# A change to a kernel

A Trainium2 kernel in raw Bass. Each change is traced through the code before it is run; then its result is given, and at the end why.

## The inputs

From the reference program:

~~~python
D_MODEL = 1024
BATCH = 1
SEQ = 512
DEPTH = 1
DEC_BATCH = 8
DEC_SEQ = 8
PAST_LEN = 2048
PAGE_SIZE = 128
HEAD_DIM = 64
D_ATTN = D_MODEL // 2
N_HEADS = D_ATTN // HEAD_DIM
N_KV_HEADS = N_HEADS // 4
GQA_GROUP = N_HEADS // N_KV_HEADS
KV_DIM = N_KV_HEADS * HEAD_DIM
N_BRANCH = 3
CMP_LEN = 32
CMP_STRIDE = 16
CMP_HIDDEN = HEAD_DIM
SEL_BLOCK = 64
N_SEL = 16
WINDOW = 512
ROT_DIM = HEAD_DIM // 4
ROPE_THETA = 500000.0
D_CONV = D_MODEL - D_ATTN
CONV_W = 3
D_MIX = D_ATTN + D_CONV
D_FF = ((8 * D_MODEL + 3 * 256 - 1) // (3 * 256)) * 256
N_IN = D_ATTN + 2 * N_BRANCH * KV_DIM + N_BRANCH * N_HEADS + 3 * D_CONV
Q_BLOCK = 64
EPS = 1e-6
NEG_INF = -1e30
SEL_BONUS = 1e3
kernel_name = 'hymba_nsa_shortconv_adaln_step'
~~~

The reference program's inputs, by name, type and shape:

~~~text
x_prompt: float32 [1, 512, 1024]
x_sample: float32 [8, 8, 1024]
cache_k_cmp: float32 [1, 160, 128, 2, 64]
cache_v_cmp: float32 [1, 160, 128, 2, 64]
cache_k_slc: float32 [1, 160, 128, 2, 64]
cache_v_slc: float32 [1, 160, 128, 2, 64]
state_k_win: float32 [1, 8, 512, 2, 64]
state_v_win: float32 [1, 8, 512, 2, 64]
state_conv: float32 [1, 8, 2, 512]
page_table: int32 [8, 16]
c_prompt: float32 [1, 1024]
c_sample: float32 [8, 1024]
w_ada: float32 [1, 1024, 6144]
b_ada: float32 [1, 6144]
ln1_g: float32 [1, 1024]
w_in: float32 [1, 1024, 2840]
q_norm_g: float32 [1, 64]
k_norm_g: float32 [1, 3, 64]
pe_cmp: float32 [1, 32, 64]
w_ck1: float32 [1, 2048, 64]
w_ck2: float32 [1, 64, 64]
w_cv1: float32 [1, 2048, 64]
w_cv2: float32 [1, 64, 64]
w_conv: float32 [1, 3, 512]
attn_out_g: float32 [1, 512]
conv_out_g: float32 [1, 512]
w_o: float32 [1, 1024, 1024]
ln2_g: float32 [1, 1024]
w_gu: float32 [1, 1024, 5632]
w_down: float32 [1, 2816, 1024]
~~~

## The kernel

This version passes the check below. Parts that the changes do not touch are left out, as marked.

~~~python
from contextlib import ExitStack
import concourse.bass as bass
import numpy as np
from concourse import mybir
ALU = mybir.AluOpType
ACT = mybir.ActivationFunctionType
AX = mybir.AxisListType.X
F32 = mybir.dt.float32
F32R = mybir.dt.float32r
I32 = mybir.dt.int32
U32 = mybir.dt.uint32
D = 1024
SEQ, NB, NQ = 512, 8, 8
TS = NB * NQ
TOK = SEQ + TS
HALF = TOK // 2
HD, NH, NKV, G = 64, 8, 2, 4
# ... lines 18 to 20 left out
PCH = SEQ // 16
PNC = PCH - 1
# ... lines 23 to 27 left out
NEG = -1e30
QS = HD ** -0.5
WR = 4
CR = 4
TM = [128, 128, 128, 128, TS]
TQ, TKC, TVC, TKS, TVS, TKW, TVW, TG, TEND = 0, 512, 640, 768, 896, 1024, 1152, 1280, 1304
# ... lines 34 to 49 stand in the diff
    c[:, C_ID:C_ID + 128] = np.eye(128)
    inv = np.float32(500000.0) ** (-np.arange(8, dtype=np.float32) * np.float32(2.0) / np.float32(16))
    def cs(pos):
        ang = pos.astype(np.float32)[:, None] * inv[None, :]
        return np.concatenate([np.cos(ang), np.sin(ang)], 1)
    for t in range(5):
        c[:, C_ROPE + 16 * t:C_ROPE + 16 * t + 16] = cs(t * 128 + p if t < 4 else PAST + p % NQ)
    c[:, C_ROPEC:C_ROPEC + 16] = cs(p * 16 + 31)
    c[:, C_CAUS + 384:C_CAUS + 512] = np.where(p[None, :] <= p[:, None], 0, NEG)
    n = np.arange(PNC)
    for t in range(4):
        ok = n[None, :] * 16 + 31 <= (t * 128 + p)[:, None]
        c[:, C_CMB + PNC * t:C_CMB + PNC * (t + 1)] = np.where(ok, 0, NEG)
# ... lines 63 to 77 left out
def plan_banks():
    start, ring, wide, low_ring, extra = [], [], [], [], []
# ... lines 80 to 118 left out
    for gp in range(4):
        more = gp < 3
        ring += [("S", gp, 0)] + turned(gp, 2) + [("S", gp, 1)]
        ring += [("cS", gp + 1)] * more
        ring += turned(gp, 3) + [("S", gp, 2)] + turned(gp, 4) + [("S", gp, 3)]
        ring += [("cPT", gp + 1)] * more
        ring += [("S", gp, 4), ("Sn", gp)]
        if more:
            ring.append(("imp", gp + 1))
            wide.append(("cO", gp + 1))
        ring += [("PT", gp, i) for i in range(6)]
        if more:
# ... lines 131 to 157 stand in the diff
        if t == 5:
            ring += [("gu", 0, x, 0) for x in range(2)]
        if t:
            ring += [("hT", t - 1, h) for h in range(2)]
    for i, h in GU_ORDER[1:]:
        ring += [("gu", i, x, h) for x in range(2)]
    ring += [("dn", n, t) for n in range(2) for t in range(5)]
    at, used = {}, [0] * 8
    for keys, banks in ((start, (0, 1, 2, 3, 4, 5, 7)), ([("ada", 0)], (6,)), ([("cmp", 15)], (7,)),
                        ([("in", n, t) for n in range(3) for t in range(5)], range(8)),
                        (ring[:pairs], (0, 1, 2, 3, 4, 5)), (ring[pairs:before], (0, 1, 2, 3, 4)),
                        (low_ring, (0, 1, 2, 3, 4)), (extra, (5,)),
                        (ring[before:], (0, 1, 2, 3, 4, 5)), (wide, (6, 7))):
# ... lines 171 to 184 left out
def decoder_kernel(nc, a, o):
# ... lines 186 to 188 left out
    with ExitStack() as ctx:
# ... lines 190 to 201 left out
        cst = sb("cst", C_END)
# ... lines 203 to 207 left out
        ppT = [hbuf[:, c:c + 512].rearrange("p (k n) -> p k n", k=4) for c in (0, 512, 3072, 3584)]
        ppTc = hbuf[0:PNC, 1024:2048].rearrange("p (h n) -> p h n", h=8)
        proj = sb("proj", 5 * TEND)
        pj = proj[:, :].rearrange("p (t n) -> p t n", t=5)
# ... lines 212 to 225 left out
        otmp, sqo = late[:, 1536:2048], late[:, 2048:2560]
# ... lines 227 to 229 left out
        oT = uT
# ... lines 231 to 239 left out
        vT = vTt.rearrange("p (f n) -> p f n", f=4)
# ... lines 241 to 247 left out
        vcm = att[:, 6016:7168].rearrange("p (b n) -> p b n", b=9)
# ... lines 249 to 256 left out
        psb = [late[:, 2688:3200], late[:, 3200:3712], hbuf[:, 2048:2560], hbuf[:, 2560:3072], hbuf[:, 4096:4608]]
        psb += [winb[:, 512 * i:512 * i + 512] for i in range(3)]
        ssr = late[:, 3712:4224]
        w2 = sb("w2", 128, parts=64)
        colT = sb("colT", 52)
        cT = sb("cT", 256)
        stT = sb("stT", 64)
        modt = sb("modt", 288)
        mod = modt[:, :].rearrange("p (l x k b) -> p l x k b", l=2, x=2, k=8)
        gains = sb("gains", 256)
        ulast = sb("ulast", 72)
# ... lines 268 to 273 stand in the diff
        imps = sb("imps", NC1)
        slv = late[0:64, 2304:2816]
        half = slv[:, 0:2 * NC].rearrange("p (k n) -> p k n", k=2)
        slu = slv[:, 256:256 + 2 * NC].rearrange("p (k n) -> p k n", k=2)
        orows = uvT[:, 0:4 * 192]
# ... lines 279 to 282 left out
        pct = sb("pct", 8 * PNC)
        pcp = pct[:, :].rearrange("p (h n) -> p h n", h=8)
        epst = sb("epst", 1)
        ident = cst[:, C_ID:C_ID + 128]
# ... lines 287 to 299 left out
        qP = [z[:, t] for z in [pairs_at(f"qP{i}", tile, c0, 2048)[:, :].rearrange("p (t y g n) -> p t y g n", t=2, y=2, g=4)
                                for i, (tile, c0) in enumerate(((mem, 4 * TOK + 2048), (arena, 0)))] for t in range(2)]
        kP = [pairs_at(f"kP{y}", tile, c0, 1024)[:, :].rearrange("p (x n) -> p x n", x=2)
# ... lines 303 to 329 left out
        def ps(key):
            return bank[at[key][0]]
        def want_free(eng, key):
            b, n = at[key]
            if n:
                eng.wait_ge(bank_free[b], n)
        def want_filled(eng, key):
            b, n = at[key]
            eng.wait_ge(bank_filled[b], n + 1)
        def want_emptied(eng, key):
            b, n = at[key]
            eng.wait_ge(bank_free[b], n + 1)
        def fills(ins, key):
            ins.then_inc(bank_filled[at[key][0]], 1)
        def frees(ins, key):
            ins.then_inc(bank_free[at[key][0]], 1)
# ... lines 346 to 348 left out
        def weights(pe, key):
            i = chunk_of[key]
            pe.wait_ge(w_loaded[i % WR], sum(loads_of(j) for j in range(i % WR, i + 1, WR)))
            return wch[:, i % WR]
# ... lines 353 to 405 left out
        def job_acts(j):
            kc = (j - NFT) % 6
            nk = 4 if kc < 5 else NFT - 20
            raw = actT[:, 4 * kc:4 * kc + nk]
            if j % 2 == 0:
                return [[raw, hhi[:, 0:nk], hhi[:, 4:4 + nk]]]
            z = hlo_at[0][3]
            parts = [[raw[:, 0:2], z[:, 0:2], hlo_at[1][3]]]
# ... lines 414 to 419 stand in the diff
                              ).then_inc(first_pages_loaded if b < 2 else pages_loaded, 16)
        block = ctx.enter_context(nc.Block())
        @block.sync
        def _(sp):
            pages_load(sp, (1,))
            sp.dma_start(crow[0:1, :], a["c_prompt"]).then_inc(c_loaded, 16)
            sp.dma_start(crow[1:9, :], a["c_sample"]).then_inc(c_loaded, 16)
            def load(i):
                if i >= WR:
                    (kind, n, kh), last = chunks[i - WR]
# ... lines 430 to 474 left out
                src, c0 = a[{"in": "w_in", "cv": "w_in", "wo": "w_o", "dn": "w_down"}[kind]], 512 * n
# ... lines 476 to 484 left out
            def bias(piece):
# ... lines 486 to 490 left out
            for t in range(5):
# ... lines 492 to 495 left out
                sp.dma_start(xs[0:TM[t], t, :], tok_rows("x_prompt", "x_sample", t)).then_inc(x_loaded[t], 16)
# ... lines 497 to 502 left out
            def store(dst, src):
                sp.dma_start(dst, src).then_inc(stored, 16)
# ... lines 505 to 507 left out
            for c0, name in ((TKC, "p_k_cmp"), (TVC, "p_v_cmp")):
                sp.dma_start(out_rows(name), pj[:, 0:4, c0:c0 + 128]).then_inc(kvc_stored, 16)
# ... lines 510 to 552 left out
            for t in range(5):
                sp.dma_start(xin[t][0:TM[t], :], tok_rows("x_prompt", "x_sample", t)).then_inc(xin_loaded, 16)
# ... lines 555 to 564 left out
        def _(pool):
# ... lines 566 to 572 left out
            def constants_load():
                pool.dma_start(cst[:, C_ROPE:C_END], a["consts"][:, C_ROPE:C_END]).then_inc(consts_loaded, 16)
# ... lines 575 to 604 left out
            def gates_load(l):
                for y in range(2):
                    at0, cols = (2 * l + y) * 32 * 512, slice(512 * y, 512 * y + 512)
                    pool.dma_start(gbc[:, 0, cols], bass.AP(g_rows.tensor, at0, [[0, 128], [1, 512]])).then_inc(gates_in, 16)
                    pool.dma_start(gbc[0:TS, 1, cols], bass.AP(g_rows.tensor, at0 + 512, [[512, NB], [0, NQ], [1, 512]])
# ... lines 610 to 624 stand in the diff
                pool.wait_ge(h_high, t + 1)
                cols = slice(128 * t, 128 * t + 128)
                for k0, n, z, zl in hlo_at[1:]:
                    ins = low(pool, zl[:, :, cols], z[:, :, cols], hhi[:, k0:k0 + n, cols])
                ins.then_inc(h_low2, 1)
# ... lines 630 to 636 left out
        def spread_chunks(copy, u, i, n):
# ... lines 638 to 643 left out
        def _(act):
# ... lines 645 to 650 left out
            act.dma_start(cst[:, 0:C_ROPE], a["consts"][:, 0:C_ROPE]).then_inc(ident_loaded, 16)
# ... lines 652 to 654 left out
            for name, n in (("ln1_g", 8), ("ln2_g", 8), ("attn_out_g", 4), ("conv_out_g", 4)):
                dst, src = rowb[r0:r0 + n, :], a[name].rearrange("l (k p) -> (l k) p", p=128)
                if name == "attn_out_g":
                    dst = dst.rearrange("g (k d) -> g k d", k=NKV)
                    src = a[name].rearrange("l (k g d) -> (l g) k d", k=NKV, g=G)
                act.dma_start(dst, src).then_inc(gains_loaded, 16)
# ... lines 661 to 678 left out
            def hidden(u):
# ... lines 680 to 683 left out
                act.activation(slu[:, :, 0:m], half[:, :, 0:m], ACT.Silu, bias=pebt[:, x:x + 1]).then_inc(silu_ready, 1)
            def first_hidden(k):
                act.wait_ge(h1_mod, min(k + 1, 4))
                high(act.copy, h1hi[k], hT[:, k]).then_inc(h1_hi, 1)
# ... lines 688 to 700 left out
            for u in range(16):
# ... lines 702 to 710 left out
                if u == 6:
                    act.wait_ge(x_square, 5)
                    act.activation(small[:, 8:13], small[:, 0:5], ACT.Sqrt, bias=epst[:, 0:1], scale=1.0 / D).then_inc(x_root, 1)
# ... lines 714 to 725 left out
                if u == 14:
# ... lines 727 to 729 left out
                    for k in range(4, 8):
                        link(act.activation(hT[:, k, 0:SEQ], hT[:, k, 0:SEQ], ACT.Identity, bias=mod[:, 0, 1, k, 0:1],
                                            scale=mod[:, 0, 0, k, 0:1]))
# ... lines 733 to 738 left out
            for n in (0, 2):
# ... lines 740 to 743 left out
                for t in range(5):
                    want_filled(act, ("in", n, t))
                    dst, src = pj[0:TM[t], t, 512 * n:512 * n + w], ps(("in", n, t))[0:TM[t], 0:w]
                    if n == 0:
                        dst = dst.rearrange("p (g k d) -> p g k d", g=4, k=2)
                        src = src.rearrange("p (k g d) -> p g k d", k=2, g=4)
# ... lines 750 to 767 left out
            def cmp_exp(gp):
                want_emptied(act, ("cS", gp))
                act.activation(csb, csb, ACT.Exp, bias=small[:, 100:101], scale=-1.0, accum_out=small[:, 101:102]).then_inc(c_exp, 1)
# ... lines 771 to 781 left out
            for m in range(4):
                act.wait_ge(y_ready, m + 1)
                act.activation(hcT[:, m, :], vT[:, m, :], ACT.Square).then_inc(y_square, 1)
# ... lines 785 to 788 left out
                if m == 1:
# ... lines 790 to 795 left out
                    act.activation(gat[0:TS, 96:120], pj[0:TS, 4, TG:TEND], ACT.Exp, scale=-1.0).then_inc(gate_exp, 1)
# ... lines 797 to 808 left out
            def cmp_prob(t):
                act.wait_ge(p_in, t + 1)
                act.activation(pct[:, :], pct[:, :], ACT.Exp, scale=QS).then_inc(p_exp, 1)
# ... lines 812 to 819 left out
            high(act.copy, kcP[:, 0, 0:PNC], kcT[8][:, 0:PNC]).then_inc(kp_high, 1)
            for h in range(2):
                want_filled(act, ("yss", h))
                frees(act.activation(yrs[:, HALF * h:HALF * h + HALF], ps(("yss", h))[:, 0:HALF], ACT.Sqrt,
                                     bias=epst[:, 0:1], scale=1.0 / 512), ("yss", h))
            for gp in range(4):
# ... lines 826 to 834 left out
                act.activation(ssb, ssb, ACT.Exp, bias=small[:, 112:113], scale=-1.0, accum_out=small[:, 114:115]).then_inc(s_exp, 1)
                act.activation(wsb, wsb, ACT.Exp, bias=small[:, 113:114], scale=-1.0, accum_out=small[:, 115:116]).then_inc(s_exp, 1)
                for i in (0, 2, 4):
                    want_filled(act, ("PT", gp, i))
                    dst = pTw if i == 4 else pT[:, 4 * i:4 * i + 4, :]
                    frees(act.copy(dst, ps(("PT", gp, i))[:, :].rearrange("p (s n) -> p s n", s=4)), ("PT", gp, i))
# ... lines 841 to 844 left out
            def queries_high(t):
                want_filled(act, ("qP", t))
                high(act.copy, qP[t][:, 0], ps(("qP", t))[:, :].rearrange("p (g n) -> p g n", g=4)).then_inc(qp_high, 1)
            for x in range(2):
                want_filled(act, ("kP", x))
                high(act.copy, kP[0][:, x], ps(("kP", x))[:, :]).then_inc(kp_high, 1)
            queries_high(0)
            cmp_prob(0)
# ... lines 853 to 893 stand in the diff
            def second_half(t):
                want_filled(act, ("hT", t, 1))
                cols = slice(128 * t, 128 * t + 128)
                for k in range(4, 8):
                    ins = act.activation(hraw[k][:, cols], ps(("hT", t, 1))[:, 128 * (k - 4):128 * (k - 3)],
                                         ACT.Identity, bias=mod[:, 1, 1, k, 0:1], scale=mod[:, 1, 0, k, 0:1])
                frees(ins, ("hT", t, 1))
                want_emptied(act, ("hT", t, 1))
                for k0, n, z, _ in hlo_at[1:]:
                    ins = high(act.copy, hhi[:, k0:k0 + n, cols], z[:, :, cols])
# ... lines 904 to 928 left out
            for t in range(6):
                if t < 5:
# ... lines 931 to 936 left out
                    act.activation(small[0:TM[t], 24 + t:25 + t], small[0:TM[t], 16 + t:17 + t], ACT.Sqrt,
                                   bias=epst[0:TM[t], 0:1], scale=1.0 / D).then_inc(x1_root, 1)
# ... lines 939 to 958 left out
        def _(dve):
# ... lines 960 to 974 left out
            def indices(b0, b1):
                dve.scalar_tensor_tensor(idx[:, b0:b1], pti[:, b0:b1], 8.0, cst[:, C_P8:C_P8 + 1].to_broadcast([128, b1 - b0]),
                                         ALU.mult, ALU.add).then_inc(idx_ready, 1)
# ... lines 978 to 984 left out
            def mod_cols(l):
# ... lines 986 to 988 left out
                scale, shift = (mod[:, l, x].rearrange("p (m c) b -> p m c b", m=2) for x in range(2))
# ... lines 990 to 1005 left out
            def first_modulated():
# ... lines 1007 to 1013 left out
                dve.tensor_copy(small[:, 249:250], sv[:, 0, 0, 0:1]).then_inc(h1_sample, 1)
                for k in range(4):
                    dve.tensor_scalar(hT[:, k, 0:SEQ], hT[:, k, 0:SEQ], mod[:, 0, 0, k, 0:1], mod[:, 0, 1, k, 0:1],
                                      ALU.mult, ALU.add).then_inc(h1_mod, 1)
# ... lines 1018 to 1103 left out
            def norm_sum(i):
# ... lines 1105 to 1107 left out
                dve.tensor_reduce(hss[0:P, NORM_COL[i]:NORM_COL[i] + n], q, AX, ALU.add).then_inc(nrm_square, 1)
# ... lines 1109 to 1113 left out
            def norm_apply(i):
# ... lines 1115 to 1132 left out
                dve.tensor_tensor(x2, r[2], r[3], ALU.add).then_inc(nrm_done, 1)
# ... lines 1134 to 1177 left out
            def cmp_probs(gp):
                dve.wait_ge(c_exp, gp + 1)
                link(dve.reciprocal(small[:, 102:103], small[:, 101:102]))
                dve.tensor_scalar(csb, csb, small[:, 102:103], None, ALU.mult).then_inc(c_prob, 1)
# ... lines 1182 to 1220 left out
            for m in range(4):
# ... lines 1222 to 1227 left out
                dve.tensor_copy(small[:, 250:251], vT[:, m, 0:1]).then_inc(y_ready, 1)
# ... lines 1229 to 1275 left out
            def cmp_shifted(t):
                if t:
                    want_filled(dve, ("pcPT", t - 1, 1))
                mb = cst[:, C_CMB + PNC * t:C_CMB + PNC * (t + 1)].unsqueeze(1).to_broadcast([128, 4, PNC])
                for k in range(NKV):
                    key = ("pcS", t, k)
                    want_filled(dve, key)
                    frees(dve.tensor_tensor(pcp[:, 4 * k:4 * k + 4, :],
                                            ps(key)[:, 0:128].rearrange("p (h n) -> p h n", h=4)[:, :, 0:PNC], mb, ALU.add), key)
                    want_emptied(dve, key)
                link(dve.tensor_reduce(small[:, 160:168], pcp, AX, ALU.max))
                dve.tensor_tensor(pcp, pcp, small[:, 160:168].unsqueeze(2).to_broadcast([128, 8, PNC]), ALU.subtract
                                  ).then_inc(p_in, 1)
            def cmp_normed(t):
                dve.wait_ge(p_exp, t + 1)
                m01 = cst[:, C_CM01 + PNC * t:C_CM01 + PNC * (t + 1)].unsqueeze(1).to_broadcast([128, 8, PNC])
                link(dve.tensor_tensor(pcp, pcp, m01, ALU.mult))
                link(dve.tensor_reduce(small[:, 160:168], pcp, AX, ALU.add))
                link(dve.tensor_scalar(small[:, 160:168], small[:, 160:168], 1e-30, None, ALU.max))
                link(dve.reciprocal(small[:, 160:168], small[:, 160:168]))
                link(dve.tensor_tensor(small[:, 160:168], small[:, 160:168], gate[:, t, :, 0], ALU.mult))
                dve.tensor_tensor(pcp, pcp, small[:, 160:168].unsqueeze(2).to_broadcast([128, 8, PNC]), ALU.mult
                                  ).then_inc(p_prob, 1)
            def keys_low():
                dve.wait_ge(kp_high, 1)
                low(dve, kcP[:, 1, 0:PNC], kcT[8][:, 0:PNC], kcP[:, 0, 0:PNC]).then_inc(kp_low, 1)
                for x in range(2):
                    dve.wait_ge(kp_high, x + 2)
                    frees(low(dve, kP[1][:, x], ps(("kP", x))[:, :], kP[0][:, x]), ("kP", x))
            def queries_low(t):
                dve.wait_ge(qp_high, t + 1)
                frees(low(dve, qP[t][:, 1], ps(("qP", t))[:, :].rearrange("p (g n) -> p g n", g=4), qP[t][:, 0]), ("qP", t))
# ... lines 1308 to 1313 left out
            for gp in range(4):
# ... lines 1315 to 1334 left out
                dve.tensor_reduce(small[:, 113:114], small[:, 109:111], AX, ALU.min).then_inc(s_min, 1)
# ... lines 1336 to 1351 left out
                else:
                    keys_low()
                    queries_low(0)
                    cmp_shifted(0)
                dve.wait_ge(s_exp, 2 * gp + 2)
                link(dve.reciprocal(small[:, 116:118], small[:, 114:116]))
                for x in range(2):
                    key = ("O", gp, x)
                    want_filled(dve, key)
                    for i in range(4):
                        r = slice(32 * i, 32 * i + 32)
                        ins = dve.tensor_scalar(orow[r, gp, 1 + x, :], ps(key)[r, 64 * (i % 2):64 * (i % 2) + 64],
                                                small[r, 116 + x:117 + x], None, ALU.mult)
                    frees(ins, key)
                want_emptied(dve, ("cO", gp))
# ... lines 1367 to 1377 stand in the diff
                frees(dve.tensor_tensor(oT[:, :, 128 * t:128 * t + 128], ps(key)[:, :].rearrange("p (g n) -> p g n", g=G),
                                        colT[:, 16:20].unsqueeze(2).to_broadcast([128, G, 128]), ALU.mult), key)
            def sample_out():
                dve.wait_ge(rows_back, 128)
                ov = pj[0:TS, 4, 0:512].rearrange("p (h d) -> p h d", h=8)
                ot = otmp[0:TS, :].rearrange("p (h d) -> p h d", h=8)
                for x in range(3):
                    cf = gate[0:TS, 4, :, x:x + 1].to_broadcast([TS, 8, 64])
                    link(dve.tensor_tensor(ot if x else ov, osm[:, :, x, :], cf, ALU.mult))
                    if x == 1:
# ... lines 1388 to 1424 stand in the diff
                              pj[0:TS, 4, 0:512].rearrange("p (k g d) -> p g k d", g=G, k=NKV), small[0:TS, 20:21], None, ALU.mult
                              ).then_inc(a_ready, 1)
            link(dve.reciprocal(ssr[:, 0:384], ssr[:, 0:384]))
            ov = oT[:, :, 0:384]
            dve.tensor_tensor(ov, ov, ssr[:, 0:384].unsqueeze(1).to_broadcast([128, G, 384]), ALU.mult).then_inc(o_ready, 1)
            key = ("oT", 4)
            want_filled(dve, key)
            frees(dve.tensor_tensor(oT[:, :, SEQ:TOK], ps(key)[:, 0:4 * TS].rearrange("p (k n) -> p k n", k=4),
                                    colT[:, 16:20].unsqueeze(2).to_broadcast([128, 4, TS]), ALU.mult), key)
            out_raw(3)
            want_emptied(dve, ("pO", 3))
            want_emptied(dve, ("ss", 3))
            link(dve.reciprocal(ssr[:, 384:512], ssr[:, 384:512]))
            ov = oT[:, :, 384:512]
            dve.tensor_tensor(ov, ov, ssr[:, 384:512].unsqueeze(1).to_broadcast([128, G, 128]), ALU.mult).then_inc(o_ready, 1)
# ... lines 1440 to 1474 left out
            for n in range(2):
                cols = slice(512 * n, 512 * n + 512)
                for t in range(6):
                    if n and t:
                        second_norm(t - 1)
                    if t < 5:
# ... lines 1481 to 1485 left out
                        dve.tensor_tensor(xs[0:P, t, cols], x1t[0:P, i % 2, :], xin[t][0:P, cols], ALU.add).then_inc(x1_ready, 1)
# ... lines 1487 to 1490 left out
            for h in range(2):
# ... lines 1492 to 1494 left out
                for k0, n, z, zl in dst:
                    v = z[:, :, SEQ:TOK].rearrange("p k (b q) -> p k b q", b=8)
                    A, B = (mod[:, 1, x, k0:k0 + n, 1:9].unsqueeze(3).to_broadcast([128, n, 8, 8]) for x in range(2))
                    src = ps(key)[:, 64 * (k0 % 4):64 * (k0 % 4) + 64 * n].rearrange("p (k b q) -> p k b q", k=n, b=8)
# ... lines 1499 to 1521 left out
            for n in range(2):
                cols = slice(512 * n, 512 * n + 512)
                for t in range(5):
# ... lines 1525 to 1529 left out
                    dve.tensor_tensor(xs[0:P, t, cols], yt[0:P, i % 2, :], xs[0:P, t, cols], ALU.add).then_inc(out_ready, 1)
# ... lines 1531 to 1534 left out
        def _(pe):
            def turn(dst, src):
                P = src.shape[0]
                return pe.transpose(dst, src, ident[0:P, 0:P])
# ... lines 1539 to 1556 left out
            def ada_step(g, kk):
                key = ("ada", g)
                if kk == 0:
                    want_free(pe, key)
                w = weights(pe, ("ada", g, kk))
                for j in range(4):
                    ins = pe.matmul(ps(key)[32 * j:32 * j + 32, :], cT[:, 32 * kk:32 * kk + 32], w[:, j, :],
                                    start=kk == 0, stop=kk == 7)
                if kk == 7:
                    fills(ins, key)
                else:
                    ins.then_inc(ada_read, 1)
# ... lines 1569 to 1759 left out
            def turn_keys(gp, c):
                for b in range(2):
                    key = ("T", gp, c, b)
                    want_free(pe, key)
                    if c < 4:
                        kk = cache(pe, 16 + 4 * gp + b)[:, 4 * c:4 * c + 4, :]
                    else:
                        pe.wait_ge(win_loaded[0], 32 * (gp + 1))
                        kk = wnd[:, 0, b, :].rearrange("p (s n) -> p s n", s=4)
# ... lines 1769 to 1789 left out
            def turn_probs(gp):
                for i in range(6):
# ... lines 1792 to 1794 left out
                    if i < 5:
                        src = wsb[:, 0:512] if i == 4 else ssb[:, 512 * i:512 * i + 512]
# ... lines 1797 to 1835 left out
            def turn_prompt_queries(t):
                key = ("qP", t)
                want_free(pe, key)
                for g in range(G):
                    ins = turn(ps(key)[:, 128 * g:128 * g + 128], pj[:, t, 128 * g:128 * g + 128])
                fills(ins, key)
            def side_by_side(dst, t, g, keys):
                for y, (a_, b_) in enumerate(((0, 1), (1, 0), (0, 0))):
                    for k in range(NKV):
                        r = slice(64 * k, 64 * k + 64)
                        ins[k] = pe.matmul(dst[k], qP[t][r, a_, g, :], keys[b_][r], start=y == 0, stop=y == 2)
            ins = [None, None]
            def prompt_cmp_products(t):
                pe.wait_ge(kp_low, 1)
                want_emptied(pe, ("qP", t))
                for k in range(NKV):
                    want_free(pe, ("pcS", t, k))
                for g in range(G):
                    side_by_side([ps(("pcS", t, k))[:, 32 * g:32 * g + 32] for k in range(NKV)], t, g,
                                 [kcP[:, y, :] for y in range(2)])
                for k in range(NKV):
                    fills(ins[k], ("pcS", t, k))
# ... lines 1858 to 1863 left out
            for h in range(2):
                key = ("yss", h)
                want_free(pe, key)
                for m in range(4):
                    last = pe.matmul(ps(key)[:, 0:HALF], cst[:, C_ONE:C_ONE + 128], hcT[:, m, HALF * h:HALF * h + HALF],
# ... lines 1869 to 1872 left out
            for gp in range(4):
# ... lines 1874 to 1896 left out
                else:
                    turn_prompt_keys()
                    turn_prompt_queries(0)
                values(gp)
            def sum_squares(t):
                key = ("ss", t)
                want_free(pe, key)
                pe.wait_ge(a_square, t + 1)
                for g in range(G):
# ... lines 1906 to 1991 stand in the diff
                    key = ("hT", t, h)
                    want_free(pe, key)
                    for k in range(4):
                        f = 128 * (4 * h + k)
                        ins = turn(ps(key)[:, TM[t] * k:TM[t] * k + TM[t]], xnb[0:TM[t], t % 2, f:f + 128])
                    fills(ins, key)
            def gate_up(i, h):
                pe.wait_ge(h_low, 6 if h else 3)
                pe.wait_ge(h_low2, 4 if h else 3)
                pe.wait_ge(lo_ready, i + 1)
                wv = ws[:, (i + 1) % 2].rearrange("p y (k x c) -> p y k x c", k=8, x=2)
                for x in range(2):
                    key = ("gu", i, x, h)
                    want_free(pe, key)
# ... lines 2006 to 2018 stand in the diff
                    turn_normed(t - 1)
            for i, h in GU_ORDER[1:]:
                gate_up(i, h)
            for n in range(2):
                for kc in range(6):
# ... lines 2024 to 2026 left out
                    if j == NFT:
                        for t in range(5):
                            want_free(pe, ("dn", n, t))
                        for k, (hi, lo) in enumerate(acts):
# ... lines 2031 to 2074 left out
    arrays, ins, outs = {}, {}, {}
# ... lines 2076 to 2079 left out
        ins[name] = nc.dram_tensor(f"in_{name}", x.shape, _mybir.dt.from_np(x.dtype), kind="ExternalInput").ap()
# ... lines 2081 to 2085 left out
~~~

## The check

Each version is built for the chip and then run in the instruction-level simulator with its race detector on. The run must end, and the outputs must be finite and agree with the reference within bounds. A version can fail by a data race, a semaphore race, a deadlock, NaN or inf, wrong values, a read of memory that it has not written, or a refusal by the build. The simulator fills memory that was never written with NaN and refuses most reads of bytes that still belong to an earlier tile.

## Change 1, to the kernel above

~~~diff
--- before.py
+++ after.py
@@ -34,16 +34,26 @@
 C_ID, C_P8, C_ROPE, C_ROPEC, C_CAUS, C_CMB, C_CM01, C_NEW, C_WIN, C_OVL, C_TRI, C_ONE, C_END = np.cumsum(
     [0, 128, 8, 80, 16, 512, 124, 124, 256, 512, 32, 900, 128]).tolist()
 ADA_AT = {1: 0, 3: 1, 4: 2, 6: 3, 7: 4, 9: 5, 10: 6, 11: 7}
+ADA1_AT = {1: 0, 3: 1, 5: 2, 6: 3, 8: 4, 9: 5, 11: 6, 13: 7}
 X_AT = {8: (0, 1), 9: (2, 3), 10: (4,)}
 GU_ORDER = [(0, 0), (1, 0), (0, 1), (1, 1)] + [(i, h) for i in range(2, NFT) for h in range(2)]
 ADA_COLS = [(0, 2048), (3 * D, 2048), (2 * D, 1024), (5 * D, 1024)]
-NP = 4 * 2 * G
+HEADS_AT_ONCE = (4, 2, 1, 1)
+STEPS = [(t, br, tuple(range(i, i + HEADS_AT_ONCE[t]))) for t in range(4) for br in range(2) for i in range(0, G, HEADS_AT_ONCE[t])]
+NST = len(STEPS)
+FIRST = [[s for s in range(NST) if STEPS[s][0] == t][0] for t in range(4)] + [NST]
+SOFT = [sum(NKV * len(x[2]) for x in STEPS[:s]) for s in range(NST + 1)]
 LAG = 3
-NPSB = 8
-def pair(p):
-    return p // 8, p // 4 % 2, p % 4
-def step(p):
-    return p // 8, p % 8
+Q_TURN = {0: 1, 2: 2, 8: 3}
+CMP_SCORE = {1: 1, 4: 2, 10: 3}
+CMP_EXP = {2: 1, 5: 2, 11: 3}
+CMP_NORM = {3: 1, 6: 2, 12: 3}
+CMP_TURN = {1: 0, 4: 1, 7: 2, 14: 3}
+CMP_VALUE = {3: 0, 5: 1, 9: 2, 16: 3}
+OUT_SQUARE = {6: 0, 10: 1, 18: 2}
+OUT_SUM = {7: 0, 11: 1, 19: 2}
+OUT_COPY = {8: 0, 12: 1, 20: 2}
+CONV_SCALE, SAMPLE_OUT, SAMPLE_SQUARE, ADA_ROWS, MOD_TURN, MOD_COLS, GATES, ROOT = 8, 9, 13, 14, 17, 18, 17, 22
 def constants():
     c = np.zeros((128, C_END), np.float32)
     p = np.arange(128)
@@ -131,27 +141,26 @@
             ring += turned(gp + 1, 0) + turned(gp + 1, 1)
         wide += [("O", gp, 0), ("O", gp, 1)]
     low_ring += [("kP", x) for x in range(2)] + [("qP", 0)] + [("pcS", 0, k) for k in range(2)]
-    for p in range(NP + LAG + 1):
-        t, s = step(p)
-        if p < NP:
-            low_ring += [("pS", 2 * p + k) for k in range(2)]
-            if s == 1:
-                low_ring += [("pcPT", t, hh) for hh in range(2)]
-            if t < 3 and s == 2:
-                low_ring.append(("qP", t + 1))
-        if LAG <= p < NP + LAG:
-            low_ring += [("pPT", 2 * (p - LAG) + k) for k in range(2)]
-        if t < 3 and s == 4:
-            low_ring += [("pcS", t + 1, k) for k in range(2)]
-        if t and s == 5 and t < 4:
-            low_ring.append(("ss", t - 1))
-        if p == 22:
+    for s in range(NST + LAG + 1):
+        if s < NST:
+            low_ring += [("pS", s, k) for k in range(2)]
+        if s in CMP_TURN:
+            low_ring += [("pcPT", CMP_TURN[s], hh) for hh in range(2)]
+        if s in Q_TURN:
+            low_ring.append(("qP", Q_TURN[s]))
+        if LAG <= s < NST + LAG:
+            low_ring += [("pPT", s - LAG, k) for k in range(2)]
+        if s in CMP_SCORE:
+            low_ring += [("pcS", CMP_SCORE[s], k) for k in range(2)]
+        if s in OUT_SUM:
+            low_ring.append(("ss", OUT_SUM[s]))
+        if s == MOD_TURN:
             low_ring.append(("mod", 1))
     wide += [("pO", t) for t in range(4)]
     extra += [("ada", 2), ("ada", 1)]
     before = len(ring)
-    ring += [("oT", 4), ("wo", 0, 0), ("ss", 3)]
-    ring += [("wo", 0, t) for t in range(1, 5)]
+    ring += [("wo", 0, 0), ("wo", 0, 1), ("oT", 4), ("ss", 3)]
+    ring += [("wo", 0, t) for t in range(2, 5)]
     for t in range(6):
         if t < 5:
             ring.append(("wo", 1, t))
@@ -268,6 +277,7 @@
         gat = sb("gat", 120)
         gate = gat[:, :].rearrange("p (t h c) -> p t h c", t=5, h=8)
         small = sb("small", 256)
+        psum, pinv, pmin = small[:, 128:160], small[:, 176:208], small[:, 208:240]
         hss, hrt = sb("hss", NORM_COL[-1]), sb("hrt", NORM_COL[-1])
         selb = sb("selb", 512)
         sel32 = sb("sel32", 32)
@@ -414,6 +424,11 @@
             return parts + ([[raw[:, 2:4], z[:, 2:4], hlo_at[2][3]]] if nk == 4 else [])
         def act_pairs(j):
             return [(p[1][:, k], p[2][:, k]) for p in job_acts(j) for k in range(p[0].shape[1])]
+        def probs(s, k, j):
+            w = 128 * (STEPS[s][0] + 1)
+            return psb[(2 * s + k) % 8][:, w * j:w * j + w]
+        def column(s, k, j):
+            return 8 * (s % 4) + k * len(STEPS[s][2]) + j
         def pages_load(eng, seqs):
             for b in seqs:
                 eng.dma_start(pti[:, b:b + 1], bass.AP(a["page_table"].tensor, 16 * b, [[1, 16], [0, 8], [1, 1]])
@@ -610,15 +625,15 @@
                                    ).then_inc(gates_in, 16)
             want_emptied(pool, ("ada", 2))
             pool.dma_start(g_rows, arows[:, 1024:1536]).then_inc(gates_out, 16)
-            for p in range(NP):
-                t, br, g = pair(p)
-                pool.wait_ge(p_recip, p + 1)
+            for s in range(NST):
+                t, br, gs = STEPS[s]
+                pool.wait_ge(p_recip, s + 1)
                 for k in range(NKV):
-                    h, z = G * k + g, psb[(2 * p + k) % NPSB][:, 0:128 * (t + 1)]
-                    pool.tensor_scalar(z, z, small[:, 176 + 8 * br + h:177 + 8 * br + h], gate[:, t, h, 1 + br:2 + br],
-                                       ALU.mult, ALU.mult).then_inc(p_scaled, 1)
-                if p == 28:
-                    want_filled(pool, ("pS", 56))
+                    for j, g in enumerate(gs):
+                        c, h, z = column(s, k, j), G * k + g, probs(s, k, j)
+                        pool.tensor_scalar(z, z, pinv[:, c:c + 1], gate[:, t, h, 1 + br:2 + br], ALU.mult, ALU.mult).then_inc(p_scaled, 1)
+                if s == GATES:
+                    want_filled(pool, ("pS", GATES, 0))
                     pool.wait_ge(gates_out, 16)
                     gates_load(0)
             for t in range(4):
@@ -853,41 +868,43 @@
             def out_square(t):
                 want_filled(act, ("pO", t))
                 act.activation(sqo, ps(("pO", t))[:, :], ACT.Square).then_inc(a_square, 1)
-            for p in range(NP + LAG):
-                t, s = step(p)
-                if p < NP:
-                    _, br, i = pair(p)
+            for s in range(NST + LAG):
+                if s < NST:
                     for k in range(NKV):
-                        g = 2 * p + k
-                        want_emptied(act, ("pS", g))
-                        z, c0 = psb[g % NPSB][:, 0:128 * (t + 1)], 128 + 8 * br + G * k + i
-                        act.activation(z, z, ACT.Exp, bias=small[:, 144 + g % 8:145 + g % 8],
-                                       scale=-1.0, accum_out=small[:, c0:c0 + 1]).then_inc(p_soft, 1)
-                    if s == 1:
-                        for hh in range(2):
-                            want_filled(act, ("pcPT", t, hh))
-                            frees(act.copy(ppTc[:, 4 * hh:4 * hh + 4, :],
-                                           ps(("pcPT", t, hh))[0:PNC, :].rearrange("p (h n) -> p h n", h=4)), ("pcPT", t, hh))
-                    if t < 3 and s == 2:
-                        queries_high(t + 1)
-                if p >= LAG:
-                    for v in (2 * (p - LAG), 2 * (p - LAG) + 1):
-                        key, n = ("pPT", v), pair(p - LAG)[0] + 1
+                        want_emptied(act, ("pS", s, k))
+                        for j in range(len(STEPS[s][2])):
+                            z, c = probs(s, k, j), column(s, k, j)
+                            act.activation(z, z, ACT.Exp, bias=pmin[:, c:c + 1], scale=-1.0, accum_out=psum[:, c:c + 1]).then_inc(p_soft, 1)
+                if s in CMP_TURN:
+                    t = CMP_TURN[s]
+                    for hh in range(2):
+                        want_filled(act, ("pcPT", t, hh))
+                        frees(act.copy(ppTc[:, 4 * hh:4 * hh + 4, :],
+                                       ps(("pcPT", t, hh))[0:PNC, :].rearrange("p (h n) -> p h n", h=4)), ("pcPT", t, hh))
+                if s in Q_TURN:
+                    queries_high(Q_TURN[s])
+                if s >= LAG:
+                    v = s - LAG
+                    n = len(STEPS[v][2]) * (STEPS[v][0] + 1)
+                    for k in range(NKV):
+                        key = ("pPT", v, k)
                         want_filled(act, key)
-                        frees(act.copy(ppT[v % 4][:, 0:n, :], ps(key)[:, 0:128 * n].rearrange("p (k n) -> p k n", n=128)), key)
-                if t < 3 and s == 6:
-                    cmp_prob(t + 1)
-                if 0 < t < 4 and s == 4:
-                    out_square(t - 1)
-                if 0 < t < 4 and s == 6:
-                    want_filled(act, ("ss", t - 1))
-                    frees(act.copy(ssr[:, 128 * t - 128:128 * t], ps(("ss", t - 1))[:, 0:128]), ("ss", t - 1))
-                if p == 15:
+                        frees(act.copy(ppT[(2 * v + k) % 4][:, 0:n, :], ps(key)[:, 0:128 * n].rearrange("p (k n) -> p k n", n=128)), key)
+                if s in CMP_EXP:
+                    cmp_prob(CMP_EXP[s])
+                if s in OUT_SQUARE:
+                    out_square(OUT_SQUARE[s])
+                if s in OUT_COPY:
+                    t = OUT_COPY[s]
+                    want_filled(act, ("ss", t))
+                    frees(act.copy(ssr[:, 128 * t:128 * t + 128], ps(("ss", t))[:, 0:128]), ("ss", t))
+                if s == SAMPLE_SQUARE:
                     act.wait_ge(attn_ready, 1)
                     link(act.activation(sqo[0:TS, :], pj[0:TS, 4, 0:512], ACT.Square, accum_out=small[0:TS, 4:5]))
-            want_emptied(act, ("ss", 2))
-            act.activation(ssr[:, 0:384], ssr[:, 0:384], ACT.Sqrt, bias=epst[:, 0:1], scale=1.0 / 512)
-            act.activation(small[0:TS, 12:13], small[0:TS, 4:5], ACT.Sqrt, bias=epst[0:TS, 0:1], scale=1.0 / 512).then_inc(a_root, 1)
+                if s == ROOT:
+                    want_emptied(act, ("ss", 2))
+                    act.activation(ssr[:, 0:384], ssr[:, 0:384], ACT.Sqrt, bias=epst[:, 0:1], scale=1.0 / 512)
+                    act.activation(small[0:TS, 12:13], small[0:TS, 4:5], ACT.Sqrt, bias=epst[0:TS, 0:1], scale=1.0 / 512).then_inc(a_root, 1)
             out_square(3)
             want_filled(act, ("ss", 3))
             frees(act.activation(ssr[:, 384:512], ps(("ss", 3))[:, 0:128], ACT.Sqrt, bias=epst[:, 0:1], scale=1.0 / 512), ("ss", 3))
@@ -1367,11 +1384,10 @@
                 want_emptied(dve, ("O", gp, 1))
                 dve.tensor_copy(small[:, 251:252], orow[:, gp, 2, 0:1]).then_inc(o_row, 1)
             cmp_normed(0)
-            def inverse_sums(p):
-                _, br, g = pair(p)
-                dve.wait_ge(p_soft, 2 * p + 2)
-                sums, inv = (small[:, c:c + 8].rearrange("p (k g) -> p k g", k=NKV)[:, :, g] for c in (128 + 8 * br, 176 + 8 * br))
-                dve.reciprocal(inv, sums).then_inc(p_recip, 1)
+            def inverse_sums(s):
+                dve.wait_ge(p_soft, SOFT[s + 1])
+                c = slice(column(s, 0, 0), column(s, 0, 0) + NKV * len(STEPS[s][2]))
+                dve.reciprocal(pinv[:, c], psum[:, c]).then_inc(p_recip, 1)
             def out_raw(t):
                 key = ("pO", t)
                 dve.wait_ge(a_square, t + 1)
@@ -1388,37 +1404,39 @@
                         link(dve.tensor_tensor(ov, ov, ot, ALU.add))
                     if x == 2:
                         dve.tensor_tensor(ov, ov, ot, ALU.add).then_inc(attn_ready, 1)
-            for p in range(NP + 1):
-                t, s = step(p)
-                if p < NP:
+            for s in range(NST + 1):
+                if s < NST:
+                    t, _, gs = STEPS[s]
                     w = 128 * (t + 1)
-                    for g in (2 * p, 2 * p + 1):
-                        key = ("pS", g)
+                    for k in range(NKV):
+                        key = ("pS", s, k)
                         want_filled(dve, key)
-                        if g >= NPSB:
-                            want_filled(dve, ("pPT", g - NPSB))
-                        frees(dve.tensor_tensor_reduce(psb[g % NPSB][:, 0:w], ps(key)[:, 0:w], cst[:, C_CAUS + 512 - w:C_CAUS + 512],
-                                                       -QS, 3e38, ALU.add, ALU.min, small[:, 144 + g % 8:145 + g % 8]), key)
-                if p:
-                    inverse_sums(p - 1)
-                if t < 3:
-                    if s == 3:
-                        queries_low(t + 1)
-                    if s == 5:
-                        cmp_shifted(t + 1)
-                    if s == 7:
-                        cmp_normed(t + 1)
-                if p == 8:
+                        if s >= 4:
+                            want_filled(dve, ("pPT", s - 4, k))
+                        for j in range(len(gs)):
+                            c = column(s, k, j)
+                            ins = dve.tensor_tensor_reduce(probs(s, k, j), ps(key)[:, w * j:w * j + w], cst[:, C_CAUS + 512 - w:C_CAUS + 512],
+                                                           -QS, 3e38, ALU.add, ALU.min, pmin[:, c:c + 1])
+                        frees(ins, key)
+                if s:
+                    inverse_sums(s - 1)
+                if s in Q_TURN:
+                    queries_low(Q_TURN[s])
+                if s in CMP_EXP:
+                    cmp_shifted(CMP_EXP[s])
+                if s in CMP_NORM:
+                    cmp_normed(CMP_NORM[s])
+                if s == CONV_SCALE:
                     scale_conv()
-                if p == 11:
+                if s == SAMPLE_OUT:
                     sample_out()
                     dve.wait_ge(rows_out, 64)
-                if p == 17:
+                if s == ADA_ROWS:
                     ada_rows(1)
-                if p == 23:
+                if s == MOD_COLS:
                     mod_cols(1)
-                if 0 < t < 4 and s == 4:
-                    out_raw(t - 1)
+                if s in OUT_SUM:
+                    out_raw(OUT_SUM[s])
             dve.wait_ge(a_root, 1)
             link(dve.reciprocal(small[0:TS, 20:21], small[0:TS, 12:13]))
             dve.tensor_scalar(otmp[0:TS, :].rearrange("p (g k d) -> p g k d", g=G, k=NKV),
@@ -1906,86 +1924,98 @@
                     last = pe.matmul(ps(key)[:, 0:128], cst[:, C_ONE:C_ONE + 128], sqo[:, 128 * g:128 * g + 128],
                                      start=g == 0, stop=g == G - 1)
                 fills(last, key)
-            for p in range(NP + LAG + 1):
-                t, s = step(p)
-                if p < NP:
-                    _, br, i = pair(p)
+            for s in range(NST + LAG + 1):
+                if s < NST:
+                    t, br, gs = STEPS[s]
                     w = 128 * (t + 1)
-                    if t == 0 and i == 0:
+                    if t == 0:
                         want_emptied(pe, ("kP", br))
                     for k in range(NKV):
-                        want_free(pe, ("pS", 2 * p + k))
-                    side_by_side([ps(("pS", 2 * p + k))[:, 0:w] for k in range(NKV)], t, i,
-                                 [kP[y][:, br, 0:w] for y in range(2)])
+                        want_free(pe, ("pS", s, k))
+                    for j, g in enumerate(gs):
+                        side_by_side([ps(("pS", s, k))[:, w * j:w * j + w] for k in range(NKV)], t, g,
+                                     [kP[y][:, br, 0:w] for y in range(2)])
                     for k in range(NKV):
-                        fills(ins[k], ("pS", 2 * p + k))
-                    if s == 1:
-                        pe.wait_ge(p_prob, t + 1)
-                        for hh in range(2):
-                            key = ("pcPT", t, hh)
-                            want_free(pe, key)
-                            for j in range(4):
-                                last = turn(ps(key)[0:PNC, 128 * j:128 * j + 128], pcp[:, 4 * hh + j, :])
-                            fills(last, key)
-                    if s == 3:
-                        key = ("pO", t)
+                        fills(ins[k], ("pS", s, k))
+                if s in CMP_TURN:
+                    t = CMP_TURN[s]
+                    pe.wait_ge(p_prob, t + 1)
+                    for hh in range(2):
+                        key = ("pcPT", t, hh)
                         want_free(pe, key)
-                        for hh in range(2):
-                            want_emptied(pe, ("pcPT", t, hh))
-                        for g in range(G):
+                        for j in range(4):
+                            last = turn(ps(key)[0:PNC, 128 * j:128 * j + 128], pcp[:, 4 * hh + j, :])
+                        fills(last, key)
+                if s in CMP_VALUE:
+                    t = CMP_VALUE[s]
+                    key = ("pO", t)
+                    want_free(pe, key)
+                    for hh in range(2):
+                        want_emptied(pe, ("pcPT", t, hh))
+                    for g in range(G):
+                        for k in range(NKV):
+                            pe.matmul(ps(key)[64 * k:64 * k + 64, 128 * g:128 * g + 128], vcm[0:PNC, 8, 64 * k:64 * k + 64],
+                                      ppTc[:, G * k + g, :], start=g == 0, stop=False)
+                if s in Q_TURN:
+                    turn_prompt_queries(Q_TURN[s])
+                if LAG <= s < NST + LAG:
+                    v = s - LAG
+                    t, _, gs = STEPS[v]
+                    for k in range(NKV):
+                        key = ("pPT", v, k)
+                        want_free(pe, key)
+                        for j in range(len(gs)):
+                            pe.wait_ge(p_scaled, SOFT[v] + len(gs) * k + j + 1)
+                            for kk in range(t + 1):
+                                last = turn(ps(key)[:, 128 * ((t + 1) * j + kk):128 * ((t + 1) * j + kk + 1)],
+                                            probs(v, k, j)[:, 128 * kk:128 * kk + 128])
+                        fills(last, key)
+                if s > LAG:
+                    v = s - LAG - 1
+                    t, br, gs = STEPS[v]
+                    for k in range(NKV):
+                        want_emptied(pe, ("pPT", v, k))
+                    for j, g in enumerate(gs):
+                        for kk in range(t + 1):
                             for k in range(NKV):
-                                pe.matmul(ps(key)[64 * k:64 * k + 64, 128 * g:128 * g + 128], vcm[0:PNC, 8, 64 * k:64 * k + 64],
-                                          ppTc[:, G * k + g, :], start=g == 0, stop=False)
-                    if t < 3 and s == 2:
-                        turn_prompt_queries(t + 1)
-                if LAG <= p < NP + LAG:
-                    for v in (2 * (p - LAG), 2 * (p - LAG) + 1):
-                        key = ("pPT", v)
-                        want_free(pe, key)
-                        pe.wait_ge(p_scaled, v + 1)
-                        for k in range(pair(p - LAG)[0] + 1):
-                            last = turn(ps(key)[:, 128 * k:128 * k + 128], psb[v % NPSB][:, 128 * k:128 * k + 128])
-                        fills(last, key)
-                if p > LAG:
-                    v = p - LAG - 1
-                    tv, bv, iv = pair(v)
-                    for k in range(NKV):
-                        want_emptied(pe, ("pPT", 2 * v + k))
-                    for kk in range(tv + 1):
-                        for k in range(NKV):
-                            c0 = (TVS, TVW)[bv] + 64 * k
-                            last = pe.matmul(ps(("pO", tv))[64 * k:64 * k + 64, 128 * iv:128 * iv + 128], pj[:, kk, c0:c0 + 64],
-                                             ppT[(2 * v + k) % 4][:, kk, :], start=False, stop=v % 8 == 7 and kk == tv)
-                    if v % 8 == 7:
-                        fills(last, ("pO", tv))
-                if t < 3 and s == 4:
-                    prompt_cmp_products(t + 1)
-                if 0 < t < 4 and s == 5:
-                    sum_squares(t - 1)
-                if p < 16 and p % 2:
-                    ada_step(1, p // 2)
-                if p == 22:
+                                c0 = (TVS, TVW)[br] + 64 * k
+                                last = pe.matmul(ps(("pO", t))[64 * k:64 * k + 64, 128 * g:128 * g + 128], pj[:, kk, c0:c0 + 64],
+                                                 ppT[(2 * v + k) % 4][:, (t + 1) * j + kk, :], start=False,
+                                                 stop=v + 1 == FIRST[t + 1] and g == G - 1 and kk == t)
+                    if v + 1 == FIRST[t + 1]:
+                        fills(last, ("pO", t))
+                if s in CMP_SCORE:
+                    prompt_cmp_products(CMP_SCORE[s])
+                if s in OUT_SUM:
+                    sum_squares(OUT_SUM[s])
+                if s in ADA1_AT:
+                    ada_step(1, ADA1_AT[s])
+                if s == MOD_TURN:
                     mod_turn(1)
             pe.wait_ge(vT_ready, 4)
-            key = ("oT", 4)
-            want_free(pe, key)
-            pe.wait_ge(a_ready, 1)
-            for k in range(4):
-                last = turn(ps(key)[:, TS * k:TS * k + TS], otmp[0:TS, 128 * k:128 * k + 128])
-            fills(last, key)
-            def project_out(n, t):
+            def project_conv(n, t):
                 key = ("wo", n, t)
                 want_free(pe, key)
+                wt = weights(pe, ("wo", n, 1))
+                for kk in range(4):
+                    pe.matmul(ps(key)[0:TM[t], :], vT[:, kk, 128 * t:128 * t + TM[t]], wt[:, kk, :], start=kk == 0, stop=False)
+            def project_heads(n, t):
+                key = ("wo", n, t)
                 if t < 4:
                     pe.wait_ge(o_ready, 1 + t // 3)
                 else:
                     want_emptied(pe, ("oT", 4))
-                for kk in range(8):
-                    wt = weights(pe, ("wo", n, kk // 4))
-                    src = oT if kk < 4 else vT
-                    ins = pe.matmul(ps(key)[0:TM[t], :], src[:, kk % 4, 128 * t:128 * t + TM[t]], wt[:, kk % 4, :],
-                                    start=kk == 0, stop=kk == 7)
-                fills(ins, key)
+                wt = weights(pe, ("wo", n, 0))
+                for kk in range(4):
+                    last = pe.matmul(ps(key)[0:TM[t], :], oT[:, kk, 128 * t:128 * t + TM[t]], wt[:, kk, :], start=False, stop=kk == 3)
+                fills(last, key)
+            def turn_sample():
+                key = ("oT", 4)
+                want_free(pe, key)
+                pe.wait_ge(a_ready, 1)
+                for k in range(4):
+                    last = turn(ps(key)[:, TS * k:TS * k + TS], otmp[0:TS, 128 * k:128 * k + 128])
+                fills(last, key)
             def turn_normed(t):
                 pe.wait_ge(x1n_ready, t + 1)
                 for h in range(2):
@@ -2006,13 +2036,19 @@
                     cols = slice(HALF * h, HALF * h + HALF)
                     fills(products(ps(key)[:, 0:HALF], [((wv[:, 0, k, x], wv[:, 1, k, x]), (hhi[:, k, cols], hlo[k][:, cols]))
                                                         for k in range(8)], True, True), key)
-            for t in range(5):
-                if t == 1:
-                    sum_squares(3)
-                project_out(0, t)
+            project_conv(0, 0)
+            project_conv(0, 1)
+            turn_sample()
+            sum_squares(3)
+            project_heads(0, 0)
+            project_heads(0, 1)
+            for t in range(2, 5):
+                project_conv(0, t)
+                project_heads(0, t)
             for t in range(6):
                 if t < 5:
-                    project_out(1, t)
+                    project_conv(1, t)
+                    project_heads(1, t)
                 else:
                     gate_up(0, 0)
                 if t:
~~~

### Trace

1. The diff, hunk by hunk.
 - Constants: `pair`/`step` give way to `STEPS`, `FIRST`, `SOFT` and the schedule tables.
 - `plan_banks`: `low_ring` is rebuilt on banks 0 to 4. `ring` now has `wo 0 0`, `wo 0 1`, `oT 4`, `ss 3`.
 - `small`: `psum` 128:160, `pinv` 176:208, `pmin` 208:240.
 - Helpers `probs` and `column`.
 - Pool: scales per head; `gates_load(0)` moves to step 17.
 - ACT: exps per head, copies, squares, and the root at step 22.
 - DVE: masked reduce per head, reciprocals per step.
 - PE: several heads per bank, table-driven work, and `wo` split into conv and head halves.

2. Steps by hand. t=0 gives steps 0 and 1 with 4 heads each. t=1 gives 2..5 with 2 heads. t=2 gives 6..13 and t=3 gives 14..21, one head each. NST=22 and FIRST=[0,2,6,14,22]. SOFT starts 0, 8, 16, 20, 24, 28, 32, 34 and ends at 64. Widths per bank are 4*128, 2*256, 384 and 512 columns, all within 512 fp32.

3. Can several heads in one bank lose sums? `side_by_side` finishes y=0..2 for one head before the next head's `start`. The Trainium skill's PSUM page says `first_mm` clears bits and not data, so finished heads survive. k=0 and k=1 use separate keys. This closes.

4. Do the statistics columns collide? `column` has period 4 steps; step 0 uses 0..7 and step 4 reuses 0..3. DVE at step s waits `want_filled(dve, ("pPT", s - 4, k))`, which follows `p_scaled`, hence the pool's read of `pinv`. ACT rewrites `psum` only after `pS` of s is emptied, and DVE issues that after `inverse_sums(s-4)`. `psb[(2s+k)%8]` also has period 4 under the same wait. `cmp_shifted` uses 160:168, outside all three views. Other users of 208:240 are in lines left out.

5. Is `ppT[(2*v+k)%4]` overwritten early? ACT writes v at iteration v+3, after PE fills `pPT` v. PE read v-2 at iteration v+2, earlier in its in-order matmul stream. Blocks number 4, 4, 3, 4, so four slots suffice, and the read index `(t+1)*j+kk` matches the turn.

6. Does `pO` start before its first addition? `CMP_VALUE` opens t=0..3 at 3, 5, 9, 16. The first additions come at s=FIRST+4: 4, 6, 10, 18. Fills come at 5, 9, 17, 25, and squares at 6, 10, 18 and after the loop. Reuse of a wide bank at s=9 needs `out_raw(0)`, done by DVE at s=7. This closes.

7. Does the planner's order match PE order? Both run pS, pcPT, qP, pPT, pcS, ss, mod in every iteration. The next question is who frees the previous key in each bank. The assignment loop body is left out; the printed part gives `low_ring` banks (0, 1, 2, 3, 4). A plain rotation puts keys five apart in one bank.

8. Positions, with kP0, kP1, qP0, pcS0 and pcS0 at 0..4:
 - s=0: pS0 5,6; qP1 7.
 - s=1: pS1 8,9; pcPT0 10,11; pcS1 12,13.
 - s=2: pS2 14,15; qP2 16.
 - s=3: pS3 17,18; pPT0 19,20.
 - s=4: pS4 21,22; pcPT1 23,24; pPT1 25,26; pcS2 27,28.
 - s=5: pS5 29,30; pPT2 31,32.
 - s=6: pS6 33,34; pPT3 35,36.
 - s=7: pS7 37,38; pcPT2 39,40; pPT4 41,42; ss0 43.
 - s=8: pS8 44,45; qP3 46; pPT5 47,48.

9. Early waits. Position 17 (pS3) needs 12 (pcS1) emptied: DVE's `cmp_shifted(1)` at s=2 needs only PE work up to 16. Position 32 (`pPT` 2, k=1) needs 27 (pcS2), freed by DVE `cmp_shifted(2)` at s=5, which needs pS5 (29,30), already issued. Position 40 needs 35, copied by ACT at s=6. Position 43 needs 38 emptied and `a_square` 1, given by ACT at s=6. All close.

10. Position 48, `("pPT", 5, 1)`, needs 43, `("ss", 0)`, emptied. Who empties `ss` 0? Only ACT, under `if s in OUT_COPY:` with `OUT_COPY = {8: 0, ...}`, so in its iteration 8. That iteration runs in this order: exps of step 8, `queries_high(3)`, the loop `for k in range(NKV): key = ("pPT", v, k)` with `want_filled(act, key)`, and only then `OUT_COPY`. With v=5, ACT waits for `("pPT", 5, 1)` to be filled before it copies `ss` 0. PE waits in `want_free(pe, key)` for `ss` 0 to be emptied before it fills `("pPT", 5, 1)`. Each waits for the other.

11. Can another path break the cycle? PE issues the turns of `pPT` 5, k=1 after the wait, and no other engine frees `ss` 0. The five keys after `ss` 0 are pS(8,0), pS(8,1), qP3, pPT(5,0), pPT(5,1); qP3 is present because `Q_TURN` has `8: 3`. In the old schedule iteration 13 ended with `ss` 0 and iteration 14 had only pS, pS, pPT, pPT before the copy in 14, so distance five fell on iteration 15. The old order was free of this cycle; the new qP3 key closes it.

12. The other sums. `ss` 1 at s=11 is followed at s=12 by pS, pS, pPT, pPT, and its copy is at 12, so it is clear. `ss` 2 at s=19 is followed the same way and copied at 20. The cycle belongs to `ss` 0 alone. pcS3 (57,58) meets pPT8 k=1 at 62, freed by DVE at s=11 without needing 62.

13. The tail. `project_conv(0,0)` and `(0,1)` open two banks, then `turn_sample` waits `a_ready`. ACT's root at s=22 follows the `ss` 2 copy at 20 and gives `a_root`, so no cycle appears. `project_heads` adds with `start=False` in its own bank. `weights` takes chunk `("wo", n, 1)` before `("wo", n, 0)`, and the load and reuse lines are left out, so nothing is concluded there.

14. Weighing. Data order, columns, widths and accumulation close. The one fault found is the PE and ACT cycle at iteration 8 between `ss` 0 and `pPT` 5, k=1. It is certain on every schedule if the five banks rotate, and only the unseen assignment lines could separate the two keys. The forecast is a deadlock.

Verdict before the run: it deadlocks (chance of passing: 17 in 100).

### Result

The version deadlocked.

~~~text
DeadlockException: Deadlock detected!
simulate(): machine quiescent with 29 timeline(s) still parked — deadlock:
  core 0 I-1313: parked on SemWait { wait: SyncWait { sync_type: semaphore, id: 103, ant_name: Some("bank_filled3"), wait_mode: sem_ge_imm, wait_value: Some(56), wait_reg: None }, receive_overhead_ns: 8 }
  core 0 I-237: parked on SemWait { wait: SyncWait { sync_type: semaphore, id: 208, ant_name: Some("ada_read"), wait_mode: sem_ge_imm, wait_value: Some(19), wait_reg: None }, receive_overhead_ns: 0 }
  core 0 I-3149: parked on SemWait { wait: SyncWait { sync_type: semaphore, id: 104, ant_name: Some("bank_filled4"), wait_mode: sem_ge_imm, wait_value: Some(56), wait_reg: None }, receive_overhead_ns: 11 }
  core 0 I-569: parked on SemWait { wait: SyncWait { sync_type: semaphore, id: 187, ant_name: Some("p_recip"), wait_mode: sem_ge_imm, wait_value: Some(9), wait_reg: None }, receive_overhead_ns: 35 }
[cut]
~~~

## Trying a fix

Step 10 found this cycle. `p_recip` at 9 fits the pool waiting for step 8; `bank_filled3` and `bank_filled4` at 56 likely are `("pPT", 5, 1)` and `("pS", 9, 0)`. `ss` 0 can be copied before iteration 8; `OUT_COPY` does this without altering the bank plan.

~~~diff
--- before.py
+++ after.py
@@ -53,5 +53,5 @@
 OUT_SQUARE = {6: 0, 10: 1, 18: 2}
 OUT_SUM = {7: 0, 11: 1, 19: 2}
-OUT_COPY = {8: 0, 12: 1, 20: 2}
+OUT_COPY = {7: 0, 12: 1, 20: 2}
 CONV_SCALE, SAMPLE_OUT, SAMPLE_SQUARE, ADA_ROWS, MOD_TURN, MOD_COLS, GATES, ROOT = 8, 9, 13, 14, 17, 18, 17, 22
 def constants():
~~~

ACT now empties `ss` 0 at the end of iteration 7. PE fills it in its own iteration 7, needing only `a_square` 1 from ACT iteration 6 and `pS` 7 emptied by DVE, so no wait returns. The later distances of five, recounted through `ss` 2, close. The risk is a hidden fault in left-out users of `small[:, 208:240]`, the weight reuse lines or the early gate load; that leaves moderate confidence. Chance of passing: 69 in 100.

The patched version passed the check.

The run confirms that copying `ss` 0 in iteration 7 removes the deadlock; it was not run on a chip. The bank readings rest on left-out assignment lines. "needing only" is too narrow: before `sum_squares(0)`, PE also waits in `pe.wait_ge(p_prob, t + 1)`, among others. The patch cures the fault. ACT now waits for that sum before step 8's exps. Moving `8: 3` in `Q_TURN` to 9 would likely serve too.

## Why change 1 failed

The rule that decides comes from the code: a bank's next fill waits for its last emptying, and each engine issues in order, so the engine that frees a bank must not first wait for the fill queued behind it. Before the change only four keys followed `ss` 0 by the end of the copy's iteration, one short of its bank's reuse. The Trainium skill's page on debugging hangs lists unsatisfiable semaphore waits as a hang cause, so a chip would hang too (not run).

The trace in hindsight. The forecast was right, by the real cause. Step 10 decided it, with step 8's count.

Steps 7 and 10 rested on a plain rotation over five banks, whose assignment lines are left out; banks 3 and 4 in the message agree with it. Step 4's doubt about other users of 208:240 and step 13's about the order of `weights` showed no failure in the patched version, whose change touches neither.

To carry over. When a schedule that rotates keys through a few PSUM banks is rewritten, number the keys and, for each bank's next fill, check that the engine freeing the previous key does not first wait for that fill, directly or through another engine's wait. An inserted key such as `("qP", 3)` can close the cycle.
